# A change to a kernel

A Trainium2 kernel in Tile for eight cores. Each change is traced through the code before it is run; then its result is given, and at the end why.

## The inputs

From the reference program:

~~~python
D_MODEL = 1024
BATCH = 1
SEQ = 512
DEPTH = 1
DEC_BATCH = 1
DEC_SEQ = 1024
PAST_LEN = 128
HEAD_DIM = 128
A_Q_HEADS = 8
A_KV_HEADS = 2
A_HALF_WINDOW = 128
A_BLOCK = 128
B_GROUPS = ((128, 1), (512, 4), (2048, 16))
B_HEADS = 4
B_BLOCK = 64
D_FF = 4 * D_MODEL
ROPE_THETA = 10000.0
EPS = 1e-6
NEG = -1e30
A_Q = A_Q_HEADS * HEAD_DIM
A_KV = A_KV_HEADS * HEAD_DIM
B_W = B_HEADS * HEAD_DIM
N_B = len(B_GROUPS)
D_IN = A_Q + 2 * A_KV + 3 * N_B * B_W + 2 * D_MODEL
kernel_name = "hybrid_window_dilated_encoder"
_drawn_inputs = setup_float32
def setup_float32(seed: int = 0) -> dict:
    key = jax.random.key(0)
    ks = jax.random.split(key, 14)
    f32 = jnp.float32
    def nrm(k, shape, scale):
        return jax.random.normal(k, shape, f32) * scale
    return {
        "x_prompt": nrm(ks[0], (BATCH, SEQ, D_MODEL), 1.0),
        "x_sample": nrm(ks[1], (DEC_BATCH, DEC_SEQ, D_MODEL), 1.0),
        "w_in": nrm(ks[2], (DEPTH, D_MODEL, D_IN), D_MODEL ** -0.5),
        "sink": nrm(ks[3], (DEPTH, A_Q_HEADS), 0.5),
        "w_a": nrm(ks[4], (DEPTH, A_Q, D_MODEL), A_Q ** -0.5),
        "w_b": nrm(ks[5], (DEPTH, B_W, D_MODEL), B_W ** -0.5),
        "w_o": nrm(ks[6], (DEPTH, D_MODEL, D_MODEL), D_MODEL ** -0.5),
        "g_pre_mix": 1.0 + nrm(ks[7], (DEPTH, D_MODEL), 0.1),
        "g_post_mix": 1.0 + nrm(ks[8], (DEPTH, D_MODEL), 0.1),
        "g_pre_mlp": 1.0 + nrm(ks[9], (DEPTH, D_MODEL), 0.1),
        "g_post_mlp": 1.0 + nrm(ks[10], (DEPTH, D_MODEL), 0.1),
        "w_1": nrm(ks[11], (DEPTH, D_MODEL, D_FF), D_MODEL ** -0.5),
        "w_2": nrm(ks[12], (DEPTH, D_FF, D_MODEL), D_FF ** -0.5),
    }
def setup_float32(seed=0):
    import zlib
    import numpy as np
    out = dict(_drawn_inputs(seed))
    spreads = {}
    factors = {'sink': 8.0}
    for name, (base, spread) in spreads.items():
        noise = np.random.default_rng([zlib.crc32(name.encode()), seed]).standard_normal(out[name].shape)
        drawn = base * np.exp(spread * noise) if base else spread * noise
        out[name] = __import__('jax').numpy.asarray(drawn.astype(out[name].dtype))
    for name, factor in factors.items():
        out[name] = (out[name] * factor).astype(out[name].dtype)
    return out
def setup_inputs():
    return {k: jnp.asarray(v).astype(jnp.bfloat16) for k, v in setup_float32(0).items()}
~~~

## The kernel

This version passes the check below.

~~~python
from contextlib import ExitStack
import numpy as np
import ml_dtypes
import concourse.bass as bass
from concourse import mybir
BF = mybir.dt.bfloat16
F32 = mybir.dt.float32
ACT = mybir.ActivationFunctionType
ALU = mybir.AluOpType
AX = mybir.AxisListType
GROUPS = [list(range(8))]
EPS = 1e-6
NEG = -1e30
SQ = float(128.0 ** -0.5)
CORES = ("core_a", "core_b", "hbm")
def input_shard_spec():
    return {"x_prompt": (None, CORES, None), "x_sample": (None, CORES, None)}
def _bf(a):
    return np.ascontiguousarray(a.astype(ml_dtypes.bfloat16))
def _token_pos(r):
    a, b = np.arange(32), np.arange(64)
    return np.concatenate([64 * r + 2 * a, 64 * r + 2 * a + 1, 128 * r + 2 * b, 128 * r + 2 * b + 1])
def _tables():
    inv = np.power(10000.0, -np.arange(64, dtype=np.float32) / 64).astype(np.float32)
    t = np.zeros((8, 128, 2, 192), np.float32)
    for r in range(8):
        ang = inv[:, None] * _token_pos(r).astype(np.float32)[None, :]
        t[r, :64, 0] = t[r, 64:, 0] = np.cos(ang)
        t[r, :64, 1] = np.sin(ang)
        t[r, 64:, 1] = -np.sin(ang)
    return _bf(t)
NAT_S = np.concatenate([2 * np.arange(64), 2 * np.arange(64) + 1])
NAT_P = np.concatenate([64 * s + 2 * np.arange(32) + e for s in range(2) for e in range(2)])
MA, MB1, MB4, MB16, NM = (3, 0), (10, 6), 14, 17, 21
def _masks():
    m = np.zeros((2, 128, NM, 128), np.float32)
    def put(p, i, ok):
        m[p, :, i] = np.where(ok, 0.0, NEG)
    o = np.arange(128)
    for p in range(2):
        for seq, nat in ((0, NAT_P), (1, NAT_S)):
            for j in range(3):
                put(p, MA[seq] + j, np.abs(nat[None, :] + 128 * (j - 1) - nat[:, None]) <= 128)
            for j in range(4):
                put(p, MB1[seq] + j, np.abs(nat[None, :] + 128 * (j - 1) - (2 * o + p)[:, None]) <= 64)
        for j in range(3):
            d = o[None, :] + 128 * (j - 1) - o[:, None]
            put(p, MB4 + j, (np.abs(d) <= 128) & (d % 2 == 0))
        for j in range(4):
            put(p, MB16 + j, (o[None, :] - o[:, None]) % 8 == 0)
    return _bf(m)
def kernel(tc, ins, outs):
    nc = tc.nc
    rope_d = nc.inline_tensor(_tables(), name="c_rope")
    mask_d = nc.inline_tensor(_masks(), name="c_mask")
    id_d = nc.inline_tensor(_bf(np.eye(128)), name="c_id")
    pid = nc.partition_id()
    par = pid % 2
    whole = ExitStack()
    whole.enter_context(tc.manual_schedule(engines={mybir.EngineType.PE}))
    cp = whole.enter_context(tc.sbuf_pool(name="const", bufs=1))
    small = whole.enter_context(tc.sbuf_pool(name="small", bufs=6))
    wpool = whole.enter_context(tc.sbuf_pool(name="wpool", bufs=11))
    pp = whole.enter_context(tc.psum_pool(name="pp", bufs=2))
    phB = ExitStack()
    pb = phB.enter_context(tc.sbuf_pool(name="pb", bufs=1, side="right"))
    atp = phB.enter_context(tc.sbuf_pool(name="attn", bufs=3, side="right"))
    ph1 = ExitStack()
    p1 = ph1.enter_context(tc.sbuf_pool(name="p1", bufs=1))
    tmp = ph1.enter_context(tc.sbuf_pool(name="tmp", bufs=2))
    warm = small.tile([1, 1], F32, name="warm")
    nc.vector.memset(warm[:], 0.0)
    nc.scalar.activation(out=warm[:], in_=warm[:], func=ACT.Sqrt)
    NOWN = (64, 128)
    xo = [p1.tile([NOWN[k], 1024], BF, name=f"xo{k}") for k in range(2)]
    for k, nm in ((1, "x_sample"), (0, "x_prompt")):
        v = ins[nm][0].rearrange("(i two) d -> two i d", two=2)
        h = NOWN[k] // 2
        for e in range(2):
            (nc.sync, nc.scalar)[e].dma_start(out=xo[k][e * h:(e + 1) * h, :], in_=v[e])
    ident = cp.tile([128, 128], BF, name="ident")
    nc.sync.dma_start(out=ident[:], in_=id_d[:, :])
    gbf = cp.tile([128, 4, 8], BF, name="gbf")
    gcols = cp.tile([128, 4, 8], F32, name="gcols")
    def gain(k, nm):
        with nc.allow_non_contiguous_dma(reason="gains"):
            nc.scalar.dma_start(out=gbf[:, k, :], in_=ins[nm][0].rearrange("(c p) -> p c", p=128))
        nc.vector.tensor_scalar(out=gcols[:, k, :], in0=gbf[:, k, :], scalar1=32.0, scalar2=None, op0=ALU.mult)
    gain(0, "g_pre_mix")
    rope_t = cp.tile([128, 2, 192], BF, name="rope_t")
    queue = []
    SYNC = mybir.DependencyInfo(mybir.DependencyClass.Sync, mybir.DependencyReason.DATA)
    def load(out, in_):
        d = nc.sync.dma_start(out=out, in_=in_)
        if len(queue) >= 3:
            tc.add_manual_dep(d.ins, queue[-3], SYNC)
        queue.append(d.ins.name)
    def wunit(src, c, parts=2):
        t = wpool.tile([128, 4096], BF, name="wslot")
        v = t[:].rearrange("p (c n) -> p c n", c=c)
        n = v.shape[2] // parts
        for q in range(parts):
            load(v[:, :, q * n:(q + 1) * n], src[:, :, q * n:(q + 1) * n])
        return v
    w_in = ins["w_in"][0].rearrange("(c p) n -> p c n", p=128)
    win_unit = lambda col: wunit(w_in[:, :, col:col + 512], 8)
    wA = [win_unit(0)]
    nc.sync.dma_start(out=rope_t[:], in_=rope_d[bass.ds(pid, 1)].rearrange("o p k n -> (o p) k n"))
    wA += [win_unit(512 * k) for k in range(1, 3)]
    wB1 = [win_unit(3072 + 512 * k) for k in range(2)]
    mask = pb.tile([128, NM, 128], BF, name="mask")
    mask_src = mask_d[bass.ds(par, 1)].rearrange("o p j k -> (o p) j k")
    load(mask[:, :6, :], mask_src[:, :6, :])
    wB1.append(win_unit(3072 + 1024))
    eps1 = cp.tile([128, 1], F32, name="eps1")
    nc.vector.memset(eps1[:], 1024 * EPS)
    eps4 = cp.tile([128, 1], F32, name="eps4")
    nc.vector.memset(eps4[:], 4096 * EPS)
    ones = cp.tile([128, 128], BF, name="ones")
    nc.vector.memset(ones[:], 1.0)
    hTo = cp.tile([128, 8, 192], BF, name="hTo")
    xTo = cp.tile([128, 8, 192], F32, name="xTo")
    ph0 = ExitStack()
    p0 = ph0.enter_context(tc.psum_pool(name="p0", bufs=4))
    for k in (1, 0):
        n, o = NOWN[k], 64 * k
        ss = small.tile([128, 2], F32, name="ss")
        junk = tmp.tile([128, 1024], BF, name="junk", bufs=1)
        nc.scalar.activation(out=junk[:n, :576], in_=xo[k][:, :576], func=ACT.Square, accum_out=ss[:n, 0:1])
        nc.vector.scalar_tensor_tensor(out=junk[:n, 576:], in0=xo[k][:, 576:], scalar=1.0, in1=xo[k][:, 576:],
                                       op0=ALU.mult, op1=ALU.mult, accum_out=ss[:n, 1:2])
        nc.vector.tensor_scalar(out=ss[:n, 0:1], in0=ss[:n, 0:1], scalar1=ss[:n, 1:2], scalar2=1024 * EPS, op0=ALU.add, op1=ALU.add)
        nc.scalar.activation(out=ss[:n, 1:2], in_=ss[:n, 0:1], func=ACT.Sqrt)
        rs = small.tile([128, 1], F32, name="rs")
        nc.vector.reciprocal(rs[:n], ss[:n, 1:2])
        dg = small.tile([128, 128], BF, name="dg")
        nc.vector.tensor_scalar(out=dg[:n], in0=ident[:n], scalar1=rs[:n, 0:1], scalar2=None, op0=ALU.mult)
        for q in range(2):
            pt = p0.tile([128, 4, 128], F32, name="p0")
            for kk in range(4):
                c = 4 * q + kk
                nc.tensor.matmul(pt[:, kk, :n], lhsT=xo[k][:, c * 128:(c + 1) * 128], rhs=dg[:n, :n], start=True, stop=True)
            if q == 0:
                nc.vector.tensor_tensor(out=hTo[:, 0:4, o:o + n], in0=pt[:, :, :n],
                                        in1=gcols[:, 0, 0:4].unsqueeze(2).to_broadcast([128, 4, n]), op=ALU.mult)
            else:
                for kk in range(4):
                    nc.scalar.activation(out=hTo[:, 4 + kk, o:o + n], in_=pt[:, kk, :n], func=ACT.Copy, scale=gcols[:, 0, 4 + kk:5 + kk])
    ph0.close()
    sinkb = cp.tile([128, 1], BF, name="sinkb")
    sinkf = cp.tile([128, 1], F32, name="sinkf")
    with nc.allow_non_contiguous_dma(reason="sink"):
        nc.scalar.dma_start(out=sinkb[:], in_=ins["sink"][:, bass.ds(pid, 1)].to_broadcast([128, 1]))
    nc.vector.tensor_copy(sinkf[:], sinkb[:])
    for k, nm in ((1, "g_post_mix"), (2, "g_pre_mlp"), (3, "g_post_mlp")):
        gain(k, nm)
    cosb = lambda m: rope_t[:, 0:1, :].to_broadcast([128, m, 192])
    def qk_tiles(w, c0, m, scale):
        raw = tmp.tile([128, 4, 192], BF, name="raw")
        for e0 in range(0, m, 2):
            ps = pp.tile([128, 2, 256], F32, name="pp")
            for e in range(2):
                col = c0 + 128 * (e0 + e)
                for c in range(8):
                    nc.tensor.matmul(ps[:, e, :192], lhsT=w[:, c, col:col + 128], rhs=hTo[:, c, :], start=(c == 0), stop=(c == 7))
            nc.scalar.activation(out=raw[:, e0:e0 + 2, :], in_=ps[:, :, :192], func=ACT.Copy, scale=scale)
        t1 = tmp.tile([128, 4, 192], BF, name="t1")
        t2 = tmp.tile([128, 4, 192], BF, name="t2")
        nc.vector.tensor_tensor(out=t1[:, :m], in0=raw[:, :m], in1=cosb(m), op=ALU.mult)
        for a, b in ((0, 64), (64, 0)):
            nc.vector.tensor_tensor(out=t2[a:a + 64, :m], in0=raw[b:b + 64, :m],
                                    in1=rope_t[b:b + 64, 1:2, :].to_broadcast([64, m, 192]), op=ALU.mult)
        return t1[:, :m], t2[:, :m]
    def add(out, a, b):
        nc.vector.tensor_tensor(out=out, in0=a, in1=b, op=ALU.add)
    def put_all(sp, ss_, t, dup):
        m = 8 // dup
        for dst, lo, n in ((sp, 0, 64), (ss_, 64, 128)):
            a, b = (z[:, :, lo:lo + n] for z in t)
            if dup > 1:
                dst = dst.rearrange("p (m d) n -> p m d n", d=dup)
                for d in range(dup):
                    add(dst[:, :, d, :], a, b)
            else:
                add(dst, a, b)
    def put_parity(sp, ss_, t):
        for dst, lo, n in ((sp, 0, 32), (ss_, 64, 64)):
            a, b = (z[:, :, lo:lo + 2 * n].rearrange("p m (e n) -> p m e n", e=2) for z in t)
            add(dst.rearrange("p (m e) n -> p m e n", e=2), a, b)
    def v_tiles(w, c0, m, dup, vp, vs):
        for k, dst in ((0, vp), (1, vs)):
            n, o = NOWN[k], 64 * k
            ps = pp.tile([128, 512], F32, name="pp")
            for c in range(8):
                nc.tensor.matmul(ps[:n, :m * 128], lhsT=hTo[:, c, o:o + n], rhs=w[:, c, c0:c0 + m * 128], start=(c == 0), stop=(c == 7))
            nc.any.tensor_copy(dst[:n].rearrange("p (m d) n -> p m d n", d=dup),
                               ps[:n, :m * 128].rearrange("p (m n) -> p m n", m=m).unsqueeze(2).to_broadcast([n, m, dup, 128]))
    def exchange(name, moves):
        with tc.collective(replica_groups=GROUPS, shared_outs=[d for d, _, _ in moves], sems=1, stream=name) as cc:
            (recv,) = cc.sems
            inc = 0
            for d, s, pat in moves:
                inc += cc.remote_dma_broadcast_einops(d, s, remote_sem=recv, rearrange=pat)
            cc.wait_inc(recv, inc, acquire=[d for d, _, _ in moves])
    PAT = "R p S f -> S p R f"
    PATD = "R p S f -> S R p f"
    def pair(pool, tag, kind, fp, fs):
        s = tmp.tile([128, 8 * 192], BF, name=f"send{kind}")
        sp = s[:, :8 * fp].rearrange("p (r n) -> p r n", r=8)
        ss_ = s[:, 8 * fp:8 * (fp + fs)].rearrange("p (r n) -> p r n", r=8)
        rp = pool.tile([128, 8, fp], BF, name=f"rp{tag}")
        rs_ = pool.tile([128, 8, fs], BF, name=f"rs{tag}")
        return sp, ss_, rp[:], rs_[:]
    def nat_bufs(pool, tag):
        vp = tmp.tile([64, 8, 128], BF, name="vp")
        vs = tmp.tile([128, 8, 128], BF, name="vs")
        rp = pool.tile([64, 8, 128], BF, name=f"rvp{tag}")
        v = pool.tile([128, 12, 128], BF, name=f"v{tag}")
        return vp, vs, rp, v
    def nat_moves(b):
        return [(b[2][:], b[0][:], PAT), (b[3][:, 4:12, :], b[1][:], PAT)]
    def nat_place(b):
        r = b[2][:].rearrange("p (t two) f -> two p t f", two=2)
        nc.vector.tensor_copy(b[3][0:64, 0:4, :], r[0])
        nc.scalar.copy(b[3][64:128, 0:4, :], r[1])
        return b[3]
    def own_bufs(tag):
        vp = tmp.tile([64, 8, 128], BF, name="vp")
        vs = tmp.tile([128, 8, 128], BF, name="vs")
        dp = nc.dram_tensor(f"dvp{tag}", [8, 64, 128], BF)
        ds_ = nc.dram_tensor(f"dvs{tag}", [8, 128, 128], BF)
        return vp, vs, dp, ds_
    def own_moves(b):
        return [(b[2][:, :, :], b[0][:], PATD), (b[3][:, :, :], b[1][:], PATD)]
    def own_place(tag, b):
        v = pb.tile([128, 6, 128], BF, name=f"v{tag}")
        ds_ = b[3].rearrange("(t two) p f -> two p t f", two=2)
        dp = b[2].rearrange("(t four) p f -> four p t f", four=4)
        for k in range(2):
            nc.sync.dma_start(out=v[64 * k:64 * k + 64, 2:6, :], in_=ds_[k][bass.ds(par * 64, 64)])
        for k in range(4):
            nc.sync.dma_start(out=v[32 * k:32 * k + 32, 0:2, :], in_=dp[k][bass.ds(par * 32, 32)])
        return v
    qA, kA = pair(p1, "qA", "q", 64, 128), pair(p1, "kA", "k", 64, 128)
    for k in range(2):
        t = qk_tiles(wA[k], 0, 4, SQ)
        for dst, lo, n in ((qA[0], 0, 64), (qA[1], 64, 128)):
            add(dst[:, 4 * k:4 * k + 4, :], t[0][:, :, lo:lo + n], t[1][:, :, lo:lo + n])
    put_all(kA[0], kA[1], qk_tiles(wA[2], 0, 2, 1.0), 4)
    bA = nat_bufs(p1, "A")
    v_tiles(wA[2], 256, 2, 4, bA[0], bA[1])
    def qk_moves(q, k):
        return [(q[2], q[0], PAT), (q[3], q[1], PAT), (k[2], k[0], PAT), (k[3], k[1], PAT)]
    exchange("A", qk_moves(qA, kA) + nat_moves(bA))
    def raw_x(k):
        n, o = NOWN[k], 64 * k
        for q in range(2):
            pt = pp.tile([128, 4, 128], F32, name="pp")
            for kk in range(4):
                c = 4 * q + kk
                nc.tensor.matmul(pt[:, kk, :n], lhsT=xo[k][:, c * 128:(c + 1) * 128], rhs=ident[:n, :n], start=True, stop=True)
            nc.any.tensor_copy(xTo[:, 4 * q:4 * q + 4, o:o + n], pt[:, :, :n])
    qB, kB, vB = {}, {}, {}
    def proj_B(g, ws):
        q = pair(pb, f"q{g}", "q", 32, 64)
        k = pair(pb, f"k{g}", "k", 64, 128) if g == 0 else pair(pb, f"k{g}", "k", 32, 64)
        b = nat_bufs(pb, "B0") if g == 0 else own_bufs(f"B{g}")
        def s0():
            put_parity(q[0], q[1], qk_tiles(ws[0], 0, 4, SQ))
        def s1():
            t = qk_tiles(ws[1], 0, 4, 1.0)
            if g == 0:
                put_all(k[0], k[1], t, 2)
            else:
                put_parity(k[0], k[1], t)
        def s2():
            v_tiles(ws[2], 0, 4, 2, b[0], b[1])
            exchange(f"B{g}", qk_moves(q, k) + (nat_moves if g == 0 else own_moves)(b))
            qB[g], kB[g], vB[g] = q[2:], k[2:], b
        return [s0, s1, s2]
    sB1 = proj_B(1, wB1)
    sB1[0]()
    sB1[1]()
    raw_x(1)
    raw_x(0)
    nat_place(bA)
    wB2 = [win_unit(1536 + 3072 + 512 * k) for k in range(3)]
    wB0 = [win_unit(1536 + 512 * k) for k in range(3)]
    load(mask[:, 6:, :], mask_src[:, 6:, :])
    psS = phB.enter_context(tc.psum_pool(name="psS", bufs=3))
    psT = phB.enter_context(tc.psum_pool(name="psT", bufs=2))
    psO = phB.enter_context(tc.psum_pool(name="psO", bufs=1))
    sendA = p1.tile([128, 8, 192], BF, name="sendA")
    recvA = cp.tile([128, 8, 192], BF, name="recvA")
    sendB = [pb.tile([128, 8, n], BF, name=f"sendB{n}") for n in (32, 64)]
    recvB = [cp.tile([128, 8, n], BF, name=f"recvB{n}") for n in (32, 64)]
    def att_s(runs, vt, sink, out_write):
        n = len(vt)
        nb = (n + 3) // 4
        S = [psS.tile([128, 512], F32, name="S") for _ in range(nb)]
        mx = small.tile([128, 8], F32, name="mx")
        nm = small.tile([128, 1], F32, name="nm")
        den = small.tile([128, 4], F32, name="den")
        P = atp.tile([128, 384 if n <= 3 else 1408], BF, name="P3" if n <= 3 else "P11", bufs=3 if n <= 3 else 2)
        wid = [min(512, n * 128 - 512 * b) for b in range(nb)]
        seg = 0
        for b in range(nb):
            todo = []
            for c0, m, mi, kap, qap in runs:
                lo, hi = max(c0, 4 * b), min(c0 + m, 4 * b + 4)
                if lo < hi:
                    cols = slice((lo - 4 * b) * 128, (hi - 4 * b) * 128)
                    nc.tensor.matmul(S[b][:, cols], lhsT=qap, rhs=kap[:, (lo - c0) * 128:(hi - c0) * 128], start=True, stop=True, skip_group_check=True)
                    todo.append((cols, mask[:, mi + lo - c0:mi + hi - c0, :].rearrange("p j k -> p (j k)")))
            for cols, mk in todo:
                nc.vector.tensor_tensor_reduce(out=S[b][:, cols], in0=S[b][:, cols], in1=mk, scale=1.0,
                                               scalar=sinkf[:, 0:1] if sink else -3e38, op0=ALU.add, op1=ALU.max, accum_out=mx[:, seg:seg + 1])
                seg += 1
        nc.vector.tensor_reduce(out=nm[:], in_=mx[:, :seg], axis=AX.X, op=ALU.max, negate=True)
        for b in range(nb):
            nc.scalar.activation(out=P[:, 512 * b:512 * b + wid[b]], in_=S[b][:, :wid[b]], func=ACT.Exp, bias=nm[:, 0:1], accum_out=den[:, b:b + 1])
        nd = nb
        if sink:
            nc.scalar.activation(out=den[:, nb:nb + 1], in_=sinkf[:], func=ACT.Exp, bias=nm[:, 0:1])
            nd += 1
        return dict(n=n, P=P, den=den, nd=nd, vt=vt, out_write=out_write)
    def att_t(st):
        n, P = st["n"], st["P"]
        ds_ = small.tile([128, 1], F32, name="ds")
        nc.vector.tensor_reduce(out=ds_[:], in_=st["den"][:, :st["nd"]], axis=AX.X, op=ALU.add)
        st["rd"] = rd = small.tile([128, 1], F32, name="rd")
        nc.vector.reciprocal(rd[:], ds_[:])
        st["PT"] = PT = atp.tile([128, 3 if n <= 3 else 11, 128], BF, name="PT3" if n <= 3 else "PT11", bufs=3 if n <= 3 else 2)
        for b0 in range(0, n, 4):
            m = min(4, n - b0)
            pt = psT.tile([128, 8, 128], BF, name="pt")
            for k in range(m):
                nc.tensor.transpose(pt[:, k, :], P[:, (b0 + k) * 128:(b0 + k + 1) * 128], ident[:])
            nc.any.tensor_copy(PT[:, b0:b0 + m, :], pt[:, :m, :])
    def att_v(st):
        n = st["n"]
        o = psO.tile([128, 512], F32, name="o")
        for k in range(n):
            nc.tensor.matmul(o[:, :128], lhsT=st["PT"][:, k, :], rhs=st["vt"][k], start=(k == 0), stop=(k == n - 1))
        st["ob"] = ob = atp.tile([128, 128], BF, name="ob")
        nc.vector.tensor_scalar(out=ob[:], in0=o[:, :128], scalar1=st["rd"][:, 0:1], scalar2=None, op0=ALU.mult)
    def att_o(st):
        oT = psT.tile([128, 8, 128], BF, name="pt")
        nc.tensor.transpose(oT[:, 0, :], st["ob"][:], ident[:])
        st["out_write"](oT[:, 0, :])
    flat = lambda t: t.rearrange("p r f -> p (r f)")
    def attn_A(seq, i):
        NB, nb0 = ((4, 0), (8, 4))[seq]
        q, k = flat(qA[2 + seq]), flat(kA[2 + seq])
        js = [j for j in range(i - 1, i + 2) if 0 <= j < NB]
        run = (0, len(js), MA[seq] + js[0] - (i - 1), k[:, js[0] * 128:(js[-1] + 1) * 128], q[:, i * 128:(i + 1) * 128])
        def wr(oT):
            if seq == 0:
                nc.any.tensor_copy(sendA[:, 2 * i:2 * i + 2, 0:64], oT.rearrange("p (d c) -> p d c", d=2))
            else:
                nc.any.tensor_copy(sendA[:, i, 64:192], oT)
        return att_s([run], [bA[3][:, nb0 + j, :] for j in js], True, wr)
    def attn_B(seq, i):
        NB, NT, nb0, ot0 = ((4, 2, 0, 0), (8, 4, 4, 2))[seq]
        js = [j for j in range(2 * i - 1, 2 * i + 3) if 0 <= j < NB]
        ts_ = [t for t in range(i - 1, i + 2) if 0 <= t < NT]
        n1, n4 = len(js), len(ts_)
        qs = slice(i * 128, (i + 1) * 128)
        q = [flat(qB[g][seq])[:, qs] for g in range(3)]
        k = [flat(kB[g][seq]) for g in range(3)]
        runs = [(0, n1, MB1[seq] + js[0] - (2 * i - 1), k[0][:, js[0] * 128:(js[-1] + 1) * 128], q[0]),
                (n1, n4, MB4 + ts_[0] - (i - 1), k[1][:, ts_[0] * 128:(ts_[-1] + 1) * 128], q[1]),
                (n1 + n4, NT, MB16, k[2], q[2])]
        vt = [vB[0][3][:, nb0 + j, :] for j in js] + [vB[1][:, ot0 + t, :] for t in ts_] + [vB[2][:, ot0 + t, :] for t in range(NT)]
        def wr(oT):
            if seq == 0:
                nc.any.tensor_copy(sendB[0][:, 4 * i:4 * i + 4, :], oT.rearrange("p (d c) -> p d c", d=4))
            else:
                nc.any.tensor_copy(sendB[1][:, 2 * i:2 * i + 2, :], oT.rearrange("p (d c) -> p d c", d=2))
        return att_s(runs, vt, False, wr)
    sB2, sB0 = proj_B(2, wB2), proj_B(0, wB0)
    blocksA = [lambda i=i: attn_A(0, i) for i in range(4)] + [lambda i=i: attn_A(1, i) for i in range(8)]
    fill = {1: [sB1[2]], 2: [sB2[0]], 4: [sB2[1]], 5: [sB2[2]], 7: [sB0[0]], 8: [sB0[1]], 10: [sB0[2]]}
    st = {}
    for i in range(len(blocksA) + 4):
        if i < len(blocksA):
            st[i] = blocksA[i]()
        for f in fill.get(i, []):
            f()
        for d, f in ((2, att_t), (3, att_v), (4, att_o)):
            if 0 <= i - d < len(blocksA):
                f(st[i - d])
    exchange("oA", [(recvA[:], sendA[:], PAT)])
    sg = [cp.tile([128, 8, 192], BF, name=f"sg{k}") for k in range(2)]
    def mm2(lhs_of, rhs_of, nk, m2):
        ps = pp.tile([128, 2, 256], F32, name="pp")
        for e in range(2):
            for c in range(nk):
                nc.tensor.matmul(ps[:, e, :192], lhsT=lhs_of(c, 2 * m2 + e), rhs=rhs_of(c), start=(c == 0), stop=(c == nk - 1))
        return ps
    wg = [win_unit(6144 + 512 * k) for k in range(4)]
    def gate(k, m2):
        ps = mm2(lambda c, m: wg[k][:, c, m * 128:(m + 1) * 128], lambda c: hTo[:, c, :], 8, m2)
        m0 = 4 * (k % 2) + 2 * m2
        nc.scalar.activation(out=sg[k // 2][:, m0:m0 + 2, :], in_=ps[:, :, :192], func=ACT.Tanh, scale=0.5)
    ph1.close()
    vB[1], vB[2] = own_place("B1", vB[1]), own_place("B2", vB[2])
    nat_place(vB[0])
    ph2 = ExitStack()
    p2 = ph2.enter_context(tc.sbuf_pool(name="p2", bufs=1, reuse_waits="tile"))
    t2p = ph2.enter_context(tc.sbuf_pool(name="t2p", bufs=2, reuse_waits="tile"))
    half = lambda nm, k: ins[nm][0].rearrange("(c p) n -> p c n", p=128)[:, :, 512 * k:512 * k + 512]
    wa = [wunit(half("w_a", k), 8) for k in range(2)]
    wb = wunit(ins["w_b"][0].rearrange("(c p) n -> p c n", p=128), 4)
    wo = [wunit(half("w_o", k), 8) for k in range(2)]
    w1 = [wunit(half("w_1", k), 8) for k in range(2)]
    more_w1 = lambda: w1.append(wunit(half("w_1", len(w1)), 8))
    bank = [lambda: pp.tile([128, 512], F32, name="pp")] * 2
    mixin = p2.tile([128, 8, 192], BF, name="mixin")
    ya = p2.tile([128, 8, 192], BF, name="ya")
    def step_a(part, m0=0):
        lo, n = ((0, 64), (64, 128))[part]
        per = 512 // n
        ps = bank[0]().rearrange("p (m n) -> p m n", n=n)
        for m in range(per):
            for c in range(8):
                col = (m0 + m) % 4 * 128
                nc.tensor.matmul(ps[:, m, :], lhsT=wa[(m0 + m) // 4][:, c, col:col + 128], rhs=recvA[:, c, lo:lo + n], start=(c == 0), stop=(c == 7))
        nc.vector.scalar_tensor_tensor(out=ya[:, m0:m0 + per, lo:lo + n], in0=sg[0][:, m0:m0 + per, lo:lo + n], scalar=1.0,
                                       in1=ps, op0=ALU.add, op1=ALU.mult)
    def step_b(part):
        r = recvB[min(part, 1)][:].rearrange("p (h e) c -> p h e c", e=2)
        ps = bank[0]().rearrange("p (m n) -> p m n", n=64)
        for m in range(8):
            for c in range(4):
                nc.tensor.matmul(ps[:, m, :], lhsT=wb[:, c, m * 128:(m + 1) * 128], rhs=r[:, c, part - 1] if part else r[:, c],
                                 start=(c == 0), stop=(c == 3))
        lo = 64 * part
        yb = t2p.tile([128, 8, 64], F32, name="yb", bufs=1)
        nc.vector.scalar_tensor_tensor(out=yb[:], in0=sg[1][:, :, lo:lo + 64], scalar=1.0, in1=ps, op0=ALU.add, op1=ALU.mult)
        nc.vector.tensor_tensor(out=mixin[:, :, lo:lo + 64], in0=yb[:], in1=ya[:, :, lo:lo + 64], op=ALU.add)
    def mm_part(lhs_of, src, nk, m0, per, part):
        ps = bank[0]().rearrange("p (m n) -> p m n", n=64)
        for e in range(per):
            for c in range(nk):
                nc.tensor.matmul(ps[:, e, :], lhsT=lhs_of(c, m0 + e), rhs=src[:, c, 64 * part:64 * part + 64], start=(c == 0), stop=(c == nk - 1))
        return ps[:, :per, :]
    def rstd(sq, eps):
        ssp = bank[1]()
        for c in range(8):
            nc.tensor.matmul(ssp[:, :64], lhsT=ones[:], rhs=sq[:, c, :], start=(c == 0), stop=(c == 7))
        rs = t2p.tile([128, 1, 64], F32, name="rs2")
        sd = t2p.tile([128, 64], F32, name="sd2")
        nc.scalar.activation(out=sd[:], in_=ssp[:, :64], func=ACT.Sqrt, bias=eps[:])
        nc.vector.reciprocal(rs[:, 0, :], sd[:])
        return rs[:].to_broadcast([128, 8, 64])
    def gcol(k, m0, m):
        return gcols[:, k, m0:m0 + m].unsqueeze(2).to_broadcast([128, m, 64])
    tt = nc.vector.tensor_tensor
    x2 = p2.tile([128, 8, 192], F32, name="x2")
    h2 = p2.tile([128, 8, 192], BF, name="h2")
    u = p2.tile([128, 32, 192], BF, name="u")
    cols = lambda part: slice(64 * part, 64 * part + 64)
    def mixer(part):
        sq = t2p.tile([128, 8, 64], BF, name="sq")
        mix = t2p.tile([128, 8, 64], F32, name="mix")
        v = mm_part(lambda c, m: wo[m // 4][:, c, (m % 4) * 128:(m % 4 + 1) * 128], mixin, 8, 0, 8, part)
        nc.scalar.activation(out=sq[:], in_=v, func=ACT.Square)
        tt(out=mix[:], in0=v, in1=gcol(1, 0, 8), op=ALU.mult)
        yield
        rs = rstd(sq, eps4)
        tt(out=mix[:], in0=mix[:], in1=rs, op=ALU.mult)
        tt(out=x2[:, :, cols(part)], in0=mix[:], in1=xTo[:, :, cols(part)], op=ALU.add)
        sq = t2p.tile([128, 8, 64], BF, name="sq")
        nc.scalar.activation(out=sq[:], in_=x2[:, :, cols(part)], func=ACT.Square)
        tt(out=mix[:], in0=x2[:, :, cols(part)], in1=gcol(2, 0, 8), op=ALU.mult)
        yield
        rs = rstd(sq, eps1)
        tt(out=h2[:, :, cols(part)], in0=mix[:], in1=rs, op=ALU.mult)
    def ffn1(part):
        for m0 in range(0, 32, 8):
            v = mm_part(lambda c, m: w1[m // 4][:, c, (m % 4) * 128:(m % 4 + 1) * 128], h2, 8, m0, 8, part)
            r = t2p.tile([128, 8, 64], BF, name="r")
            nc.scalar.activation(out=r[:], in_=v, func=ACT.Relu)
            tt(out=u[:, m0:m0 + 8, cols(part)], in0=r[:], in1=r[:], op=ALU.mult)
            yield
    def finish(part):
        sq = t2p.tile([128, 8, 64], BF, name="sq")
        yg = t2p.tile([128, 8, 64], BF, name="yg")
        xh = t2p.tile([128, 8, 64], BF, name="xh", bufs=1)
        xl = t2p.tile([128, 8, 64], BF, name="xl", bufs=1)
        xn = t2p.tile([64, 1024], F32, name="xn", bufs=1)
        nc.scalar.copy(xh[:], x2[:, :, cols(part)])
        tt(out=xl[:], in0=x2[:, :, cols(part)], in1=xh[:], op=ALU.subtract)
        yn = pyn.tile([64, 8, 128], BF, name="yn")
        def back(c0, c1):
            for c in range(c0, c1):
                nc.tensor.transpose(yn[:, c, :], yg[:, c, :], ident[:])
        for m0 in range(0, 8, 2):
            if m0 == 6:
                for q in range(2):
                    pt = bank[0]()
                    for c in range(4):
                        o = pt[:64, c * 128:(c + 1) * 128]
                        nc.tensor.matmul(o, lhsT=xh[:, 4 * q + c, :], rhs=ident[:], start=True, stop=False)
                        nc.tensor.matmul(o, lhsT=xl[:, 4 * q + c, :], rhs=ident[:], start=False, stop=True)
                    nc.scalar.copy(xn[:, 512 * q:512 * q + 512], pt[:64, :])
                back(0, 4)
            v = mm_part(lambda c, m: w2[c // 4][:, c % 4, m * 128:(m + 1) * 128], u, 32, m0, 2, part)
            nc.scalar.activation(out=sq[:, m0:m0 + 2, :], in_=v, func=ACT.Square)
            tt(out=yg[:, m0:m0 + 2, :], in0=v, in1=gcol(3, m0, 2), op=ALU.mult)
            yield
        ss = bank[1]()
        for c in range(8):
            nc.tensor.matmul(ss[:64, 0:1], lhsT=sq[:, c, :], rhs=ones[:, 0:1], start=(c == 0), stop=(c == 7))
        back(4, 8)
        sd = small.tile([128, 1], F32, name="sd3")
        nc.scalar.activation(out=sd[:64], in_=ss[:64, 0:1], func=ACT.Sqrt, bias=eps1[:64])
        rs = small.tile([128, 1], F32, name="rs3")
        nc.vector.reciprocal(rs[:64], sd[:64])
        mine = t2p.tile([64, 1024], BF, name="mine")
        v = outs[min(part, 1)][0].rearrange("(r i two) d -> two i r d", r=8, two=2)
        for q in range(2):
            f = slice(512 * q, 512 * q + 512)
            nc.vector.scalar_tensor_tensor(out=mine[:, f], in0=yn[:, 4 * q:4 * q + 4, :].rearrange("p c n -> p (c n)"), scalar=rs[:64, 0:1],
                                           in1=xn[:, f], op0=ALU.mult, op1=ALU.add)
            t = wpool.tile([128, 4096], BF, name="wslot")
            every = t[:64].rearrange("p (r f) -> p r f", r=8)
            with tc.collective(replica_groups=GROUPS, shared_outs=[every], sems=1, stream=f"out{part}{q}") as cc:
                (recv,) = cc.sems
                inc = cc.remote_dma_broadcast_einops(every, mine[:, f], remote_sem=recv, repeat="R p f -> S p R f")
                cc.wait_inc(recv, inc, acquire=[every])
            if part == 0:
                for e in range(2):
                    nc.sync.dma_start(out=v[e][:, :, f], in_=every[32 * e:32 * e + 32])
            else:
                nc.sync.dma_start(out=v[part - 1][:, :, f], in_=every)
    def step(g):
        return next(g, None)
    mx_ = [mixer(p) for p in range(3)]
    f1 = [ffn1(p) for p in range(3)]
    fin = [finish(p) for p in range(3)]
    G = [lambda g=g: gate(g // 2, g % 2) for g in range(8)]
    more2 = lambda: (more_w1(), more_w1())
    S = {("p", i): (lambda i=i: attn_B(0, i)) for i in range(2)}
    S.update({("s", i): (lambda i=i: attn_B(1, i)) for i in range(4)})
    st = {}
    def first(*b):
        st[b] = S[b]()
    T, V, O = (lambda *b: att_t(st[b])), (lambda *b: att_v(st[b])), (lambda *b: att_o(st[b]))
    M = lambda p: step(mx_[p])
    first("p", 0), G[0](), G[1]()
    first("p", 1), T("p", 0), G[2](), V("p", 0), G[3](), O("p", 0), more_w1(), more_w1()
    first("s", 0), T("p", 1), G[4](), V("p", 1), G[5](), O("p", 1), more_w1()
    exchange("oBp", [(recvB[0][:], sendB[0][:], PAT)])
    first("s", 1), T("s", 0), G[6](), V("s", 0), G[7](), O("s", 0), more_w1()
    step_a(0)
    first("s", 2), T("s", 1), step_b(0), V("s", 1), step_a(1, 0), O("s", 1), M(0)
    first("s", 3), T("s", 2), step_a(1, 4), V("s", 2), M(0), O("s", 2), T("s", 3), V("s", 3), M(0), O("s", 3), more_w1(), more_w1()
    exchange("oBs", [(recvB[1][:], sendB[1][:], PAT)])
    phB.close()
    w2p = ph2.enter_context(tc.sbuf_pool(name="w2p", bufs=1, side="right", reuse_waits="tile"))
    pm = ph2.enter_context(tc.psum_pool(name="pm", bufs=3, reuse_waits="tile"))
    pn = ph2.enter_context(tc.psum_pool(name="pn", bufs=1, reuse_waits="tile"))
    pyn = ph2.enter_context(tc.psum_pool(name="pyn", bufs=2, reuse_waits="tile"))
    bank = [lambda: pm.tile([128, 512], F32, name="pm"), lambda: pn.tile([128, 512], F32, name="pn")]
    w2_src = ins["w_2"][0].rearrange("(c p) n -> p c n", p=128)
    w2 = []
    for k in range(5):
        t = w2p.tile([128, 4, 1024], BF, name=f"w2_{k}")
        load(t[:], w2_src[:, 4 * k:4 * k + 4, :])
        w2.append(t)
    for it in (f1[0], f1[0], 1, 2, mx_[1], mx_[2], mx_[1], f1[0], mx_[2], f1[0], mx_[1], f1[1], mx_[2]):
        if isinstance(it, int):
            step_b(it)
        else:
            step(it)
    for k in (1, 2):
        for _ in f1[k]:
            pass
    for k in range(5, 8):
        w2.append(wunit(w2_src[:, 4 * k:4 * k + 4, :], 4))
    for k in range(3):
        for i in range(4):
            step(fin[k])
            if k and i == 0:
                step(fin[k - 1])
    step(fin[2])
    ph2.close()
    whole.close()
~~~

## The check

Each version is built for the chip and then run in the instruction-level simulator with its race detector on. The run must end, and the outputs must be finite and agree with the reference within bounds. A version can fail by a data race, a semaphore race, a deadlock, NaN or inf, wrong values, a read of memory that it has not written, or a refusal by the build. The simulator fills memory that was never written with NaN and refuses most reads of bytes that still belong to an earlier tile. Tile gives a tile its slot at its first write; tiles of one tag take their slots in the order in which the code first writes them, while other ready work may be reordered; a deadlock over slots is found when the kernel is built.

## Change 1, to the kernel above

~~~diff
--- before.py
+++ after.py
@@ -82,10 +82,10 @@
     nc.sync.dma_start(out=ident[:], in_=id_d[:, :])
     gbf = cp.tile([128, 4, 8], BF, name="gbf")
     gcols = cp.tile([128, 4, 8], F32, name="gcols")
-    def gain(k, nm):
+    def gain(k, nm, scale=32.0):
         with nc.allow_non_contiguous_dma(reason="gains"):
             nc.scalar.dma_start(out=gbf[:, k, :], in_=ins[nm][0].rearrange("(c p) -> p c", p=128))
-        nc.vector.tensor_scalar(out=gcols[:, k, :], in0=gbf[:, k, :], scalar1=32.0, scalar2=None, op0=ALU.mult)
+        nc.vector.tensor_scalar(out=gcols[:, k, :], in0=gbf[:, k, :], scalar1=scale, scalar2=None, op0=ALU.mult)
     gain(0, "g_pre_mix")
     rope_t = cp.tile([128, 2, 192], BF, name="rope_t")
     queue = []
@@ -112,10 +112,6 @@
     mask_src = mask_d[bass.ds(par, 1)].rearrange("o p j k -> (o p) j k")
     load(mask[:, :6, :], mask_src[:, :6, :])
     wB1.append(win_unit(3072 + 1024))
-    eps1 = cp.tile([128, 1], F32, name="eps1")
-    nc.vector.memset(eps1[:], 1024 * EPS)
-    eps4 = cp.tile([128, 1], F32, name="eps4")
-    nc.vector.memset(eps4[:], 4096 * EPS)
     ones = cp.tile([128, 128], BF, name="ones")
     nc.vector.memset(ones[:], 1.0)
     hTo = cp.tile([128, 8, 192], BF, name="hTo")
@@ -152,17 +148,19 @@
     with nc.allow_non_contiguous_dma(reason="sink"):
         nc.scalar.dma_start(out=sinkb[:], in_=ins["sink"][:, bass.ds(pid, 1)].to_broadcast([128, 1]))
     nc.vector.tensor_copy(sinkf[:], sinkb[:])
-    for k, nm in ((1, "g_post_mix"), (2, "g_pre_mlp"), (3, "g_post_mlp")):
-        gain(k, nm)
+    gain(1, "g_post_mix")
+    gain(2, "g_pre_mlp", 1.0)
+    gain(3, "g_post_mlp")
     cosb = lambda m: rope_t[:, 0:1, :].to_broadcast([128, m, 192])
-    def qk_tiles(w, c0, m, scale):
+    def qk_tiles(w, c0, m, scale, split=False):
         raw = tmp.tile([128, 4, 192], BF, name="raw")
         for e0 in range(0, m, 2):
             ps = pp.tile([128, 2, 256], F32, name="pp")
             for e in range(2):
                 col = c0 + 128 * (e0 + e)
-                for c in range(8):
-                    nc.tensor.matmul(ps[:, e, :192], lhsT=w[:, c, col:col + 128], rhs=hTo[:, c, :], start=(c == 0), stop=(c == 7))
+                for lo, hi in ((64, 192), (0, 64)) if split else ((0, 192),):
+                    for c in range(8):
+                        nc.tensor.matmul(ps[:, e, lo:hi], lhsT=w[:, c, col:col + 128], rhs=hTo[:, c, lo:hi], start=(c == 0), stop=(c == 7))
             nc.scalar.activation(out=raw[:, e0:e0 + 2, :], in_=ps[:, :, :192], func=ACT.Copy, scale=scale)
         t1 = tmp.tile([128, 4, 192], BF, name="t1")
         t2 = tmp.tile([128, 4, 192], BF, name="t2")
@@ -193,7 +191,7 @@
             ps = pp.tile([128, 512], F32, name="pp")
             for c in range(8):
                 nc.tensor.matmul(ps[:n, :m * 128], lhsT=hTo[:, c, o:o + n], rhs=w[:, c, c0:c0 + m * 128], start=(c == 0), stop=(c == 7))
-            nc.any.tensor_copy(dst[:n].rearrange("p (m d) n -> p m d n", d=dup),
+            (nc.vector.tensor_copy, nc.scalar.copy)[k](dst[:n].rearrange("p (m d) n -> p m d n", d=dup),
                                ps[:n, :m * 128].rearrange("p (m n) -> p m n", m=m).unsqueeze(2).to_broadcast([n, m, dup, 128]))
     def exchange(name, moves):
         with tc.collective(replica_groups=GROUPS, shared_outs=[d for d, _, _ in moves], sems=1, stream=name) as cc:
@@ -243,7 +241,7 @@
         return v
     qA, kA = pair(p1, "qA", "q", 64, 128), pair(p1, "kA", "k", 64, 128)
     for k in range(2):
-        t = qk_tiles(wA[k], 0, 4, SQ)
+        t = qk_tiles(wA[k], 0, 4, SQ, split=(k == 0))
         for dst, lo, n in ((qA[0], 0, 64), (qA[1], 64, 128)):
             add(dst[:, 4 * k:4 * k + 4, :], t[0][:, :, lo:lo + n], t[1][:, :, lo:lo + n])
     put_all(kA[0], kA[1], qk_tiles(wA[2], 0, 2, 1.0), 4)
@@ -336,14 +334,14 @@
             pt = psT.tile([128, 8, 128], BF, name="pt")
             for k in range(m):
                 nc.tensor.transpose(pt[:, k, :], P[:, (b0 + k) * 128:(b0 + k + 1) * 128], ident[:])
-            nc.any.tensor_copy(PT[:, b0:b0 + m, :], pt[:, :m, :])
+            (nc.vector.tensor_copy if b0 in (0, 8) and n > 3 else nc.scalar.copy)(PT[:, b0:b0 + m, :], pt[:, :m, :])
     def att_v(st):
         n = st["n"]
         o = psO.tile([128, 512], F32, name="o")
         for k in range(n):
             nc.tensor.matmul(o[:, :128], lhsT=st["PT"][:, k, :], rhs=st["vt"][k], start=(k == 0), stop=(k == n - 1))
         st["ob"] = ob = atp.tile([128, 128], BF, name="ob")
-        nc.vector.tensor_scalar(out=ob[:], in0=o[:, :128], scalar1=st["rd"][:, 0:1], scalar2=None, op0=ALU.mult)
+        nc.scalar.activation(out=ob[:], in_=o[:, :128], func=ACT.Copy, scale=st["rd"][:, 0:1])
     def att_o(st):
         oT = psT.tile([128, 8, 128], BF, name="pt")
         nc.tensor.transpose(oT[:, 0, :], st["ob"][:], ident[:])
@@ -356,9 +354,9 @@
         run = (0, len(js), MA[seq] + js[0] - (i - 1), k[:, js[0] * 128:(js[-1] + 1) * 128], q[:, i * 128:(i + 1) * 128])
         def wr(oT):
             if seq == 0:
-                nc.any.tensor_copy(sendA[:, 2 * i:2 * i + 2, 0:64], oT.rearrange("p (d c) -> p d c", d=2))
+                nc.scalar.copy(sendA[:, 2 * i:2 * i + 2, 0:64], oT.rearrange("p (d c) -> p d c", d=2))
             else:
-                nc.any.tensor_copy(sendA[:, i, 64:192], oT)
+                nc.scalar.copy(sendA[:, i, 64:192], oT)
         return att_s([run], [bA[3][:, nb0 + j, :] for j in js], True, wr)
     def attn_B(seq, i):
         NB, NT, nb0, ot0 = ((4, 2, 0, 0), (8, 4, 4, 2))[seq]
@@ -374,9 +372,9 @@
         vt = [vB[0][3][:, nb0 + j, :] for j in js] + [vB[1][:, ot0 + t, :] for t in ts_] + [vB[2][:, ot0 + t, :] for t in range(NT)]
         def wr(oT):
             if seq == 0:
-                nc.any.tensor_copy(sendB[0][:, 4 * i:4 * i + 4, :], oT.rearrange("p (d c) -> p d c", d=4))
+                nc.scalar.copy(sendB[0][:, 4 * i:4 * i + 4, :], oT.rearrange("p (d c) -> p d c", d=4))
             else:
-                nc.any.tensor_copy(sendB[1][:, 2 * i:2 * i + 2, :], oT.rearrange("p (d c) -> p d c", d=2))
+                nc.scalar.copy(sendB[1][:, 2 * i:2 * i + 2, :], oT.rearrange("p (d c) -> p d c", d=2))
         return att_s(runs, vt, False, wr)
     sB2, sB0 = proj_B(2, wB2), proj_B(0, wB0)
     blocksA = [lambda i=i: attn_A(0, i) for i in range(4)] + [lambda i=i: attn_A(1, i) for i in range(8)]
@@ -449,10 +447,10 @@
         ssp = bank[1]()
         for c in range(8):
             nc.tensor.matmul(ssp[:, :64], lhsT=ones[:], rhs=sq[:, c, :], start=(c == 0), stop=(c == 7))
+        sd = t2p.tile([128, 64], F32, name="sd2")
+        nc.vector.tensor_copy(sd[:], ssp[:, :64])
         rs = t2p.tile([128, 1, 64], F32, name="rs2")
-        sd = t2p.tile([128, 64], F32, name="sd2")
-        nc.scalar.activation(out=sd[:], in_=ssp[:, :64], func=ACT.Sqrt, bias=eps[:])
-        nc.vector.reciprocal(rs[:, 0, :], sd[:])
+        nc.gpsimd.tensor_scalar(out=rs[:, 0, :], in0=sd[:], scalar1=eps, scalar2=-0.5, op0=ALU.add, op1=ALU.pow)
         return rs[:].to_broadcast([128, 8, 64])
     def gcol(k, m0, m):
         return gcols[:, k, m0:m0 + m].unsqueeze(2).to_broadcast([128, m, 64])
@@ -460,6 +458,7 @@
     x2 = p2.tile([128, 8, 192], F32, name="x2")
     h2 = p2.tile([128, 8, 192], BF, name="h2")
     u = p2.tile([128, 32, 192], BF, name="u")
+    sq2 = p2.tile([128, 8, 192], BF, name="sq2")
     cols = lambda part: slice(64 * part, 64 * part + 64)
     def mixer(part):
         sq = t2p.tile([128, 8, 64], BF, name="sq")
@@ -468,15 +467,11 @@
         nc.scalar.activation(out=sq[:], in_=v, func=ACT.Square)
         tt(out=mix[:], in0=v, in1=gcol(1, 0, 8), op=ALU.mult)
         yield
-        rs = rstd(sq, eps4)
+        rs = rstd(sq, 4096 * EPS)
         tt(out=mix[:], in0=mix[:], in1=rs, op=ALU.mult)
         tt(out=x2[:, :, cols(part)], in0=mix[:], in1=xTo[:, :, cols(part)], op=ALU.add)
-        sq = t2p.tile([128, 8, 64], BF, name="sq")
-        nc.scalar.activation(out=sq[:], in_=x2[:, :, cols(part)], func=ACT.Square)
-        tt(out=mix[:], in0=x2[:, :, cols(part)], in1=gcol(2, 0, 8), op=ALU.mult)
-        yield
-        rs = rstd(sq, eps1)
-        tt(out=h2[:, :, cols(part)], in0=mix[:], in1=rs, op=ALU.mult)
+        tt(out=h2[:, :, cols(part)], in0=x2[:, :, cols(part)], in1=gcol(2, 0, 8), op=ALU.mult)
+        nc.scalar.activation(out=sq2[:, :, cols(part)], in_=x2[:, :, cols(part)], func=ACT.Square)
     def ffn1(part):
         for m0 in range(0, 32, 8):
             v = mm_part(lambda c, m: w1[m // 4][:, c, (m % 4) * 128:(m % 4 + 1) * 128], h2, 8, m0, 8, part)
@@ -490,32 +485,60 @@
         xh = t2p.tile([128, 8, 64], BF, name="xh", bufs=1)
         xl = t2p.tile([128, 8, 64], BF, name="xl", bufs=1)
         xn = t2p.tile([64, 1024], F32, name="xn", bufs=1)
-        nc.scalar.copy(xh[:], x2[:, :, cols(part)])
-        tt(out=xl[:], in0=x2[:, :, cols(part)], in1=xh[:], op=ALU.subtract)
+        et = small.tile([128, 1], F32, name="et")
         yn = pyn.tile([64, 8, 128], BF, name="yn")
+        ss = bank[1]()
+        def prep():
+            nc.scalar.copy(xh[:], x2[:, :, cols(part)])
+            tt(out=xl[:], in0=x2[:, :, cols(part)], in1=xh[:], op=ALU.subtract)
+        def residual():
+            for q in range(2):
+                pt = bank[0]()
+                for c in range(4):
+                    o = pt[:64, c * 128:(c + 1) * 128]
+                    nc.tensor.matmul(o, lhsT=xh[:, 4 * q + c, :], rhs=ident[:], start=True, stop=False)
+                    nc.tensor.matmul(o, lhsT=xl[:, 4 * q + c, :], rhs=ident[:], start=False, stop=True)
+                nc.scalar.copy(xn[:, 512 * q:512 * q + 512], pt[:64, :])
+            for c in range(8):
+                nc.tensor.matmul(ss[:64, 1:2], lhsT=sq2[:, c, cols(part)], rhs=ones[:, 0:1], start=(c == 0), stop=(c == 7))
+            e2 = small.tile([128, 1], F32, name="e2")
+            nc.vector.tensor_scalar(out=e2[:64], in0=ss[:64, 1:2], scalar1=1024 * EPS, scalar2=None, op0=ALU.add)
+            nc.vector.tensor_scalar(out=et[:64], in0=e2[:64], scalar1=e2[:64, 0:1], scalar2=EPS / 1024, op0=ALU.mult, op1=ALU.mult)
+        def evac2(v, m0, per):
+            nc.scalar.activation(out=sq[:, m0:m0 + per, :], in_=v, func=ACT.Square)
+            tt(out=yg[:, m0:m0 + per, :], in0=v, in1=gcol(3, m0, per), op=ALU.mult)
         def back(c0, c1):
             for c in range(c0, c1):
                 nc.tensor.transpose(yn[:, c, :], yg[:, c, :], ident[:])
-        for m0 in range(0, 8, 2):
-            if m0 == 6:
-                for q in range(2):
-                    pt = bank[0]()
-                    for c in range(4):
-                        o = pt[:64, c * 128:(c + 1) * 128]
-                        nc.tensor.matmul(o, lhsT=xh[:, 4 * q + c, :], rhs=ident[:], start=True, stop=False)
-                        nc.tensor.matmul(o, lhsT=xl[:, 4 * q + c, :], rhs=ident[:], start=False, stop=True)
-                    nc.scalar.copy(xn[:, 512 * q:512 * q + 512], pt[:64, :])
-                back(0, 4)
-            v = mm_part(lambda c, m: w2[c // 4][:, c % 4, m * 128:(m + 1) * 128], u, 32, m0, 2, part)
-            nc.scalar.activation(out=sq[:, m0:m0 + 2, :], in_=v, func=ACT.Square)
-            tt(out=yg[:, m0:m0 + 2, :], in0=v, in1=gcol(3, m0, 2), op=ALU.mult)
-            yield
-        ss = bank[1]()
+        if part == 0:
+            ps = pp.tile([128, 512], F32, name="pp").rearrange("p (m n) -> p m n", n=64)
+            for c in range(32):
+                for m in range(8):
+                    nc.tensor.matmul(ps[:, m, :], lhsT=w2[c // 4][:, c % 4, m * 128:(m + 1) * 128], rhs=u[:, c, cols(part)],
+                                     start=(c == 0 and m == 0), stop=(c == 31), skip_group_check=True)
+                if c % 4 == 3:
+                    if c == 27:
+                        prep()
+                    if c == 31:
+                        evac2(ps, 0, 8)
+                    yield
+            residual()
+            back(0, 4)
+        else:
+            for m0 in range(0, 8, 2):
+                if m0 == 4:
+                    prep()
+                if m0 == 6:
+                    residual()
+                    back(0, 4)
+                v = mm_part(lambda c, m: w2[c // 4][:, c % 4, m * 128:(m + 1) * 128], u, 32, m0, 2, part)
+                evac2(v, m0, 2)
+                yield
         for c in range(8):
             nc.tensor.matmul(ss[:64, 0:1], lhsT=sq[:, c, :], rhs=ones[:, 0:1], start=(c == 0), stop=(c == 7))
         back(4, 8)
         sd = small.tile([128, 1], F32, name="sd3")
-        nc.scalar.activation(out=sd[:64], in_=ss[:64, 0:1], func=ACT.Sqrt, bias=eps1[:64])
+        nc.scalar.activation(out=sd[:64], in_=ss[:64, 0:1], func=ACT.Sqrt, bias=et[:64])
         rs = small.tile([128, 1], F32, name="rs3")
         nc.vector.reciprocal(rs[:64], sd[:64])
         mine = t2p.tile([64, 1024], BF, name="mine")
@@ -556,7 +579,8 @@
     first("s", 1), T("s", 0), G[6](), V("s", 0), G[7](), O("s", 0), more_w1()
     step_a(0)
     first("s", 2), T("s", 1), step_b(0), V("s", 1), step_a(1, 0), O("s", 1), M(0)
-    first("s", 3), T("s", 2), step_a(1, 4), V("s", 2), M(0), O("s", 2), T("s", 3), V("s", 3), M(0), O("s", 3), more_w1(), more_w1()
+    first("s", 3), T("s", 2), step_a(1, 4), V("s", 2), M(0), O("s", 2), T("s", 3), V("s", 3), more_w1(), more_w1(), O("s", 3)
+    nc.scalar.activation(out=warm[:], in_=warm[:], func=ACT.Sqrt)
     exchange("oBs", [(recvB[1][:], sendB[1][:], PAT)])
     phB.close()
     w2p = ph2.enter_context(tc.sbuf_pool(name="w2p", bufs=1, side="right", reuse_waits="tile"))
@@ -570,7 +594,7 @@
         t = w2p.tile([128, 4, 1024], BF, name=f"w2_{k}")
         load(t[:], w2_src[:, 4 * k:4 * k + 4, :])
         w2.append(t)
-    for it in (f1[0], f1[0], 1, 2, mx_[1], mx_[2], mx_[1], f1[0], mx_[2], f1[0], mx_[1], f1[1], mx_[2]):
+    for it in (f1[0], f1[0], 1, 2, mx_[1], mx_[2], f1[0], mx_[1], f1[0], mx_[2], fin[0], fin[0]):
         if isinstance(it, int):
             step_b(it)
         else:
@@ -580,10 +604,12 @@
             pass
     for k in range(5, 8):
         w2.append(wunit(w2_src[:, 4 * k:4 * k + 4, :], 4))
-    for k in range(3):
+    for _ in range(6):
+        step(fin[0])
+    for k in (1, 2):
         for i in range(4):
             step(fin[k])
-            if k and i == 0:
+            if i == 0:
                 step(fin[k - 1])
     step(fin[2])
     ph2.close()
~~~

### Trace

1. The hunks in order.
   - `gain` takes `scale`, and gain 2 gets 1.0.
   - `eps1` and `eps4` leave `cp`.
   - `qk_tiles` gains `split`, which changes the columns of a `pp` bank.
   - `v_tiles`, `att_t`, `att_v` and both `wr` functions name their engines.
   - `rstd` copies to `sd2`, then runs a GpSimd `pow` into `rs2`.
   - `sq2` joins `p2`.
   - `mixer` loses a yield and its second `rstd`.
   - `finish` gains `et`, `e2`, a second column of `ss`, and for part 0 one `pp` bank holding eight sums.
   - The schedule drops one `M(0)`, moves `more_w1`, adds a `warm` Sqrt, and starts `fin[0]` early.

2. Split projection. For `e=0`, columns 64..191 run c=0..7 with start at c=0, then columns 0..63 run c=0..7. Does the second start harm the first sum? The Trainium skill's PSUM page says a first matmul clears the bank's written bits, not its data. The 64..191 group has already added its last term, so nothing more accumulates there. All 192 columns are written before `raw` is evacuated.

3. Named engines. `nc.scalar.copy` and `nc.vector.tensor_copy` read PSUM and write SBUF bf16. In `att_t` with n=11, b0=0 and 8 go to Vector and 4 to Scalar; with n=3 the single group goes to Scalar. `att_v` passes `scale=st["rd"][:, 0:1]`, a [128,1] pointer operand in SBUF written by `reciprocal` one stage earlier. The `v_tiles` source keeps its [n, m, dup, 128] shape for both engines.

4. Can GpSimd take the new `rstd`? `sd` is an SBUF copy made by Vector from `ssp`, and `rs` is SBUF, so no PSUM operand reaches GpSimd. `eps` is now a Python float: the remaining caller gives `4096 * EPS`, and no printed line still names `eps1` or `eps4`. The value is (sum+eps)^-0.5, as with Sqrt and reciprocal. Whether the build accepts `pow` there is not settled by a printed line.

5. Does the algebra hold without the second norm? Write s = (mean+EPS)^-0.5, mean taken over x2². Formerly h2 = x2·g·s. Now h2 = x2·g with gain scale 1.0. Relu squared then multiplies by 1/s², so y' = y/s². The last norm needs 32·g·y'/sqrt(Σy'² + 1024·EPS/s⁴). Since 1/s² = e2/1024 with e2 = Σx2²+1024·EPS, the term is e2²·EPS/1024. The line multiplies `e2` by `e2[:64, 0:1]` and by `EPS / 1024`, which matches. `ss[:64, 1:2]` comes from lhsT [128,64] and rhs [128,1], so tokens lie on partitions, as the bias `et[:64]` requires.

6. Generator counts. A mixer now has one yield, so two steps: `M(0)` appears twice, and mx_[1] and mx_[2] appear twice each in the list. `f1[0]` appears four times, all before `fin[0]`. For part 0 yields fall at c=3, 7, ..., 31, eight in all: two in the list and six in the loop. The ninth step, after `fin[1]`'s first, runs `residual`, `back` and the output. `prep` at c=27 writes `xh`/`xl` before `residual` reads them.

7. Does fin[0] read `w2` too early? Its first two steps use c=0..7, hence `w2[0]` and `w2[1]`. Steps 3..8 use `w2[2]`..`w2[7]`, after the appends of 5..7. All 32 chunks of `u` for part 0 exist by then. `sq2` and `x2` are written by the second mixer step.

8. Eight sums in one bank. At c=0,m=0 start clears the whole 2 KiB bank on all four quadrants. At m=1..7 the bits of those columns are clear, so each overwrites; at c=1 the bits are set and each adds; c=31 stops all eight. This is the skill's idiom of one first matmul per bank with disjoint columns. PE follows the manual order. Does another tile intrude? The `pp` pool stays open, and after the gates `bank` points at `pm` and `pn`, so no later code writes that slot. Evacuation comes at c=31 only.

9. Slots. `pn` has one buffer. `ss` of part 0 is first written in its ninth step, after every `rstd`. `ss` of part 1 is first written at `m0 == 6`, after fin[0] ended at i=0; part 2 follows fin[1] the same way. `xh`, `xl` and `xn` with one buffer keep that order. `sq` and `yg`: part 0 at c=31, part 1 next, part 2 after fin[0] finishes, two buffers. No cycle appears. PSUM banks: pp 2 + pm 3 + pn 1 + pyn 2 = 8.

10. `more_w1` before `O("s", 3)`: the units of `wslot` are first written in the old order. The last two w1 units stand at indices 27 and 28 and need the slots of `wa`, last read in `step_a(1, 4)`, issued earlier. Live then are wb, wo (2) and w1 (8), which is 11.

11. SBUF before `phB` closes, bytes per partition.
    - `const`: 21504.
    - `small`: (256 + 12·32)·6 = 3840, with `et` and `e2`.
    - `wpool`: 90112.
    - `p2`: 3072+3072+6144+3072+12288+3072 = 30720.
    - `t2p`: yb 2048, rs2 512, sd2 512, sq 2048, mix 4096, r 2048, yg 2048, xh 1024, xl 1024, xn 4096, mine 4096 = 23552.
    - `pb`: 25856.
    - `attn`: 2304+5632+2304+5632+768 = 16640.

    The sum is 212224. The SBUF page gives 224 − 16 = 208 KiB, or 212992, so 768 bytes remain. Later `w2p` takes 40960 where the right side held 42496.

12. `warm` stays in `small` under its own tag, was set to 0.0, and Sqrt of 0 is 0. `ss` column 1 is read by Vector while PE may start column 0 of the same bank; Tile tracks same-bank pairs of two engines and serializes them. GpSimd's `pow` for part 0 precedes the `oBs` exchange in code and needs nothing from it, so no wait circle forms.

13. Weighing. No wrong value, unwritten read or slot circle was found. The riskiest new access is the shared `pp` bank, closed by `start=(c == 0 and m == 0)` with disjoint columns. The remaining doubts are the tight SBUF margin and the build's view of `pow` on GpSimd. A pass is expected.

Verdict before the run: it passes the check (chance of passing: 77 in 100).

### Result

The version was refused by the build.

~~~text
AssertionError: tensor_scalar on nc.gpsimd: op0=add and op1=pow must each be one of bypass, add, subtract, mult, max, min, is_equal, is_gt, is_ge, is_le, is_lt, the Pool engine's TENSOR_SCALAR op set (neuron-cc: NCC_IXCG966 "Instruction engine check failed (Pool)"; a bit-vector op pair is a Vector-engine-only form there, NCC_IBIR766). not_equal and the bit-vector ops run on nc.vector.tensor_scalar; divide, pow, mod and abs_max on neither engine's tensor_scalar
~~~

## Trying a fix

The build refuses a `tensor_scalar` on `nc.gpsimd` with `op0=add` and `op1=pow`. Change 1 put that pair into `rstd`, and it is the only GpSimd instruction and the only `pow` printed. Step 4 left its acceptance open. The message's list holds `add` but not `pow`, and it excludes `pow` from the Vector engine's `tensor_scalar` too, so moving the line there cannot help. A repair must supply (sum+eps)^-0.5 from accepted operations. Vector can add the float `eps` while copying `ssp` into `sd`; a Scalar Sqrt in place and a Vector reciprocal, both forms already used in this kernel, finish it. This keeps the float argument, the SBUF copy and the removal of `eps1` and `eps4`, and adds no tile to the tight SBUF margin.

~~~diff
--- before.py
+++ after.py
@@ -449,7 +449,8 @@
             nc.tensor.matmul(ssp[:, :64], lhsT=ones[:], rhs=sq[:, c, :], start=(c == 0), stop=(c == 7))
         sd = t2p.tile([128, 64], F32, name="sd2")
-        nc.vector.tensor_copy(sd[:], ssp[:, :64])
+        nc.vector.tensor_scalar(out=sd[:], in0=ssp[:, :64], scalar1=eps, scalar2=None, op0=ALU.add)
+        nc.scalar.activation(out=sd[:], in_=sd[:], func=ACT.Sqrt)
         rs = t2p.tile([128, 1, 64], F32, name="rs2")
-        nc.gpsimd.tensor_scalar(out=rs[:, 0, :], in0=sd[:], scalar1=eps, scalar2=-0.5, op0=ALU.add, op1=ALU.pow)
+        nc.vector.reciprocal(rs[:, 0, :], sd[:])
         return rs[:].to_broadcast([128, 8, 64])
     def gcol(k, m0, m):
~~~

No `pow` and no GpSimd arithmetic remains, and the three steps give the same value: Vector adds, Scalar takes the root, Vector inverts. `sd2` and `rs2` keep their sizes and two buffers, so the total stays 212224 bytes. The refusal came while the kernel was being written out, so the later lines, above all the eight sums in one `pp` bank and the tight SBUF margin, are still untested. Their recount holds, which makes a pass likely. Chance of passing: 80 in 100.

The patched version passed the check.

The run confirms that the Vector add, Scalar Sqrt and Vector reciprocal pass the check; the patched version was not run on a chip. The patch cures the fault for the check. It gives up the move of this root from Scalar to GpSimd, so each `rstd` issues a Scalar `Sqrt` again. In the code the first of these, in the second `M(0)`, still follows the last attention `Exp`, which `first("s", 3)` issues. "The only GpSimd instruction" is too broad: it is the only printed `nc.gpsimd` call. No other line needs mending.

## Why change 1 failed

The message itself gives the deciding rule: each op of a Pool `tensor_scalar` must be in the listed set, whatever memory its operands lie in. `rstd` is first called in the second `M(0)`, on the row that begins `first("s", 3)`, so an AssertionError at the call itself would likely come there. Shapes, memory and schedule play no part. Before the change the root was a `Sqrt` activation followed by `nc.vector.reciprocal`, which asks neither engine for a power.

On a chip. The build refuses this version, so no program exists and nothing reaches a chip.

The trace in hindsight. Step 4 stood on the faulty line. It checked that `sd` and `rs` lie in SBUF and that the value was right, then left the operation itself open. Step 13 named that doubt again, yet expected a pass, and the verdict put it at 77.

The printed code gave a warning. The kernel before the change prints no `nc.gpsimd` call and no `ALU.pow`. The line is thus a first use of both, an op-legality question apart from the memory question. The exact op set is known only from the message.

Step 8 is loose: after the gates, `step_a(0)`, `step_a(1, 0)`, `step_a(1, 4)`, `step_b(0)` and both `M(0)` calls still draw on `pp`; `bank` is rebound only after `phB.close()`. Its conclusion stands, because the eight-sum bank is first written after that. The sum of 212224 bytes in step 11 recounts correctly, as do the `wslot` indices in step 10. The patched version passed with the same tiles and the same eight-sum bank.

To carry over. When a change moves arithmetic to GpSimd, check each ALU op against the op set of that instruction on that engine, besides operand memory. `pow` is refused in `tensor_scalar` on GpSimd and on Vector; a `Sqrt` activation followed by a Vector reciprocal gives the power -0.5.
